# A change to a kernel

A Trainium2 kernel in Tile. Each change is traced through the code before it is run; then its result is given, and at the end why.

## The inputs

From the reference program:

~~~python
D_MODEL = 1024
BATCH = 1
SEQ = 256
DEPTH = 2
N_MEM = 256
POOL_WIDTH = 256
POOL_GROUPS = 4
POOL_GROUP_DIM = POOL_WIDTH // POOL_GROUPS
POOL_WINDOWS = (2, 4, 8, 16)
DA_HEADS = 4
DA_HEAD_DIM = 64
DA_V_DIM = 2 * DA_HEAD_DIM
DA_WIDTH = DA_HEADS * DA_V_DIM
CA_HEADS = 4
CA_HEAD_DIM = 64
CA_WIDTH = CA_HEADS * CA_HEAD_DIM
IN_SPLITS = (POOL_WIDTH, POOL_WIDTH + DA_WIDTH, POOL_WIDTH + 2 * DA_WIDTH, POOL_WIDTH + 3 * DA_WIDTH)
IN_WIDTH = POOL_WIDTH + 3 * DA_WIDTH + CA_WIDTH
N_BRANCH = 3
D_FF = 2816
ROPE_THETA = 500000.0
ROPE_DIM = DA_HEAD_DIM // 4
Q_BLOCK = 128
NORM_EPS = 1e-6
LAMBDA_STD = 0.1
kernel_name = "hybrid_pool_diffattn_memxattn_macaron_encoder"
_drawn_inputs = setup_inputs
def setup_inputs(seed: int = 0) -> dict:
    key = jax.random.key(seed)
    ks = jax.random.split(key, 32)
    f32 = jnp.float32
    def nrm(k, shape, fan_in):
        return jax.random.normal(k, shape, f32) * (fan_in ** -0.5)
    def gain(k, shape):
        return 1.0 + 0.05 * jax.random.normal(k, shape, f32)
    L, D = DEPTH, D_MODEL
    return {
        "x": jax.random.normal(ks[0], (BATCH, SEQ, D), f32),
        "mem": jax.random.normal(ks[1], (BATCH, N_MEM, D), f32),
        "positions": jnp.broadcast_to(jnp.arange(SEQ, dtype=jnp.int32), (BATCH, SEQ)),
        "ffn1_pre_g": gain(ks[2], (L, D)),
        "ffn1_w_up": nrm(ks[3], (L, D, 2 * D_FF), D),
        "ffn1_w_down": nrm(ks[4], (L, D_FF, D), D_FF),
        "ffn1_post_g": gain(ks[5], (L, D)),
        "mix_pre_g": gain(ks[6], (L, D)),
        "w_in": nrm(ks[7], (L, D, IN_WIDTH), D),
        "pool_w": nrm(ks[8], (L, POOL_GROUPS, POOL_GROUP_DIM, POOL_GROUP_DIM), POOL_GROUP_DIM),
        "pool_scale": gain(ks[9], (L, POOL_WIDTH)),
        "da_lambda_q1": LAMBDA_STD * jax.random.normal(ks[10], (L, DA_HEAD_DIM), f32),
        "da_lambda_k1": LAMBDA_STD * jax.random.normal(ks[11], (L, DA_HEAD_DIM), f32),
        "da_lambda_q2": LAMBDA_STD * jax.random.normal(ks[12], (L, DA_HEAD_DIM), f32),
        "da_lambda_k2": LAMBDA_STD * jax.random.normal(ks[13], (L, DA_HEAD_DIM), f32),
        "da_subln_g": gain(ks[14], (L, DA_V_DIM)),
        "mem_norm_g": gain(ks[15], (L, D)),
        "w_mem_kv": nrm(ks[16], (L, D, 2 * CA_WIDTH), D),
        "w_gate": nrm(ks[17], (L, D, N_BRANCH * D), D),
        "b_gate": 0.01 * jax.random.normal(ks[18], (L, N_BRANCH * D), f32),
        "w_br_pool": nrm(ks[19], (L, POOL_WIDTH, D), POOL_WIDTH),
        "w_br_da": nrm(ks[20], (L, DA_WIDTH, D), DA_WIDTH),
        "w_br_ca": nrm(ks[21], (L, CA_WIDTH, D), CA_WIDTH),
        "w_out": nrm(ks[22], (L, D, D), D),
        "mix_post_g": gain(ks[23], (L, D)),
        "ffn2_pre_g": gain(ks[24], (L, D)),
        "ffn2_w_up": nrm(ks[25], (L, D, 2 * D_FF), D),
        "ffn2_w_down": nrm(ks[26], (L, D_FF, D), D_FF),
        "ffn2_post_g": gain(ks[27], (L, D)),
    }
def setup_inputs(seed=0):
    import zlib
    import numpy as np
    out = dict(_drawn_inputs(seed))
    spreads = {}
    factors = {}
    for name, (base, spread) in spreads.items():
        noise = np.random.default_rng([zlib.crc32(name.encode()), seed]).standard_normal(out[name].shape)
        drawn = base * np.exp(spread * noise) if base else spread * noise
        out[name] = __import__('jax').numpy.asarray(drawn.astype(out[name].dtype))
    for name, factor in factors.items():
        out[name] = (out[name] * factor).astype(out[name].dtype)
    return out
~~~

## The kernel

This version passes the check below. Parts that the changes do not touch are left out, as marked.

~~~python
import math
from contextlib import ExitStack
import concourse.bass as bass
import concourse.tile as tile
from concourse import mybir
from concourse.masks import make_identity
from concourse._compat import with_exitstack
F32 = mybir.dt.float32
F32R = mybir.dt.float32r
BF16 = mybir.dt.bfloat16
I32 = mybir.dt.int32
AF = mybir.ActivationFunctionType
ALU = mybir.AluOpType
AX = mybir.AxisListType
P = 128
D = 1024
KT = D // P
S = 256
DEPTH = 2
D_FF = 2816
NUP = D_FF // P
NPR = NUP // 2
EPS = 1e-6
MAGIC = 12582912.0
TURN = 6.283185
HEADS = 4
QSCALE = 64 ** -0.5
WARM = 11
FINE = 5
T_DOWN = 26
T_UP = 36
T_ROPE = 13
T_SC = (242, 336)
T_KT = (200, 222)
T_DA = (186, 210, 278, 302)
T_PV = (193, 218, 285, 310)
T_LN = (232, 324)
T_CA = (372, 396)
T_CAV = (391, 402)
N_CST = 2 * S + 16 + 80
@with_exitstack
def encoder_kernel(ctx, tc, x_d, xt_d, mem_d, memt_d, pos_d, w_d, gains_d, cols_d, lamv_d, poolw_d, cst_d, out_d):
    nc = tc.nc
    PSUM = bass.MemoryType.PSUM
    const = ctx.enter_context(tc.tile_pool(name="const", bufs=1))
    rawp = ctx.enter_context(tc.tile_pool(name="rawp", bufs=3))
    wts = ctx.enter_context(tc.tile_pool(name="wts", bufs=5))
    xts = ctx.enter_context(tc.tile_pool(name="xts", bufs=2))
    hids = ctx.enter_context(tc.tile_pool(name="hids", bufs=12))
    mixp = ctx.enter_context(tc.tile_pool(name="mixp", bufs=1))
    s4 = ctx.enter_context(tc.tile_pool(name="s4", bufs=2))
    s2 = ctx.enter_context(tc.tile_pool(name="s2", bufs=5))
    gbp = ctx.enter_context(tc.tile_pool(name="gbp", bufs=2))
    small = ctx.enter_context(tc.tile_pool(name="small", bufs=8))
    accp = ctx.enter_context(tc.tile_pool(name="accp", bufs=4, space=PSUM))
    mmp = ctx.enter_context(tc.tile_pool(name="mmp", bufs=2, space=PSUM))
    def acc_bank():
        return accp.tile([P, 512], F32, name="acc")
    def ma_bank():
        return mmp.tile([P, 512], F32, name="ma")
    def mb_bank():
        return mmp.tile([P, 512], F32, name="mb")
    def t2(shape=(P, 512), dt=F32):
        return s2.tile(list(shape), dt, name="s2")
    def sm(n):
        return small.tile([P, n], F32, name="sm")
    x = [const.tile([P, D], F32, name=f"x{c}") for c in range(2)]
    def load_x(c):
        for b in range(2):
            fs = slice(b * 512, (b + 1) * 512)
            nc.sync.dma_start(out=x[c][:, fs], in_=x_d[c * P:(c + 1) * P, fs])
    def gain(row):
        g = gbp.tile([P, D], F32, name="gain")
        nc.sync.dma_start(out=g, in_=gains_d[row].partition_broadcast(P))
        return g
    nxt = [0, 0]
    first_low, first_high = [], []
    raws = []
    fine = [0]
    def load_unit(parts=1):
        raw = rawp.tile([P, 2048], F32, name="raw")
        n = 2048 // parts
        for i in range(parts):
            nc.sync.dma_start(out=raw[:, i * n:(i + 1) * n], in_=w_d[nxt[0]][:, i * n:(i + 1) * n])
        nxt[0] += 1
        raws.append(raw)
    def next_unit():
        parts = 4 if fine[0] > 0 else 2
        fine[0] -= 1
        if not raws:
            load_unit()
        raw = raws.pop(0)
        h = wts.tile([P, 2048], F32R, name="wh")
        l = wts.tile([P, 2048], F32R, name="wl")
        n = 2048 // parts
        for s in range(parts):
            cs = slice(s * n, (s + 1) * n)
            high = nc.scalar.copy(out=h[:, cs], in_=raw[:, cs])
            low = nc.vector.tensor_tensor(out=l[:, cs], in0=raw[:, cs], in1=h.bitcast(F32)[:, cs], op=ALU.subtract)
            if nxt[1] < 2:
                first_low.append(low)
                first_high.append(high)
        nxt[1] += 1
        return h, l
    mhalf = const.tile([P, 4], F32, name="mhalf")
    nc.gpsimd.memset(mhalf, -0.5)
    ident = const.tile([P, P], F32, name="ident")
    make_identity(nc, ident)
    def issue_after(late, early):
        for i in late:
            tc.add_manual_dep(i.ins, early.ins.name, mybir.DependencyInfo(mybir.DependencyClass.NoSync, mybir.DependencyReason.DATA),
                              reason="issue order")
    def in_order(ins):
        for early, late in zip(ins, ins[1:]):
            issue_after([late], early)
    def rsqrt(v, n, r=None):
        r = sm(n) if r is None else r
        nc.gpsimd.tensor_tensor(out=r, in0=v, in1=mhalf[:, :n], op=ALU.pow)
        return r
    def rstd_of(halves, fold=1.0, between=None, into=None, listed=False):
        s, sq = sm(2), []
        for i, h in enumerate(halves):
            junk = small.tile([P, 512], BF16, name="junk", bufs=2)
            sq.append(nc.scalar.activation(out=junk, in_=h, func=AF.Square, scale=fold / 32.0, accum_out=s[:, i:i + 1]))
        v = sm(1)
        var = nc.vector.tensor_scalar(out=v, in0=s[:, 0:1], scalar1=s[:, 1:2], scalar2=fold * fold * EPS, op0=ALU.add, op1=ALU.add)
        if between:
            between(var)
        r = rsqrt(v, 1, into)
        return (var, sq) if listed else r
    def split(ps, h, l):
        high = nc.scalar.copy(out=h, in_=ps)
        return high, nc.vector.tensor_tensor(out=l, in0=ps, in1=h.bitcast(F32), op=ALU.subtract)
    def halves(t):
        return [t[:, 0:512], t[:, 512:1024]]
    def xt_pair():
        t = xts.tile([P, 2, 2, KT, P], F32R, name="xhl")
        return t[:, 0], t[:, 1], t.rearrange("p s c k t -> p (s c) k t")
    def gained_split(out, src, col):
        high = nc.scalar.activation(out=out[0], in_=src, func=AF.Copy, scale=col)
        return high, nc.vector.scalar_tensor_tensor(out=out[1], in0=src, scalar=col, in1=out[0].bitcast(F32), op0=ALU.mult, op1=ALU.subtract)
    def load_tokens(c, b):
        t = hids.tile([P, 4, P], F32, name="hid")
        nc.sync.dma_start(out=t, in_=xt_d[c][:, b * 512:(b + 1) * 512].rearrange("p (k t) -> p k t", t=P))
        return t
    def first_tokens(c, b, t, xx):
        cols = [3 * DEPTH + 4 * b + k for k in range(4)]
        return [gained_split((xx[0][:, c, 4 * b + k, :], xx[1][:, c, 4 * b + k, :]), t[:, k, :], colt[:, cols[k]:cols[k] + 1]) for k in range(4)]
    def pre_norm(c, src, g, xx):
        xh, xl, _ = xx
        xn = s4.tile([P, D], F32, name="s4")
        def gained(var):
            for b in range(2):
                fs = slice(b * 512, (b + 1) * 512)
                issue_after([nc.vector.tensor_tensor(out=xn[:, fs], in0=src[b], in1=g[:, fs], op=ALU.mult)], var)
        r = rstd_of(src, 1.0, gained)
        for b in range(2):
            fs = slice(b * 512, (b + 1) * 512)
            nc.vector.tensor_scalar(out=xn[:, fs], in0=xn[:, fs], scalar1=r, scalar2=None, op0=ALU.mult)
        def turn():
            tps = []
            for b in range(2):
                ps = mb_bank()
                for k in range(4):
                    i = 4 * b + k
                    tps.append(nc.tensor.transpose(out=ps[:, k * P:(k + 1) * P], in_=xn[:, i * P:(i + 1) * P], identity=ident))
                pv = ps.rearrange("p (k t) -> p k t", t=P)
                split(pv, xh[:, c, b * 4:b * 4 + 4, :], xl[:, c, b * 4:b * 4 + 4, :])
            return tps
        return turn
    def post_norm(c, banks, g, half_step):
        ts = [t2(), t2()]
        def gained(var):
            for b in range(2):
                nc.vector.tensor_tensor(out=ts[b], in0=banks[b], in1=g[:, b * 512:(b + 1) * 512], op=ALU.mult)
        r = rstd_of(banks, 2.0 if half_step else 1.0, gained)
        for b in range(2):
            fs = slice(b * 512, (b + 1) * 512)
            nc.vector.scalar_tensor_tensor(out=x[c][:, fs], in0=ts[b], scalar=r, in1=x[c][:, fs], op0=ALU.mult, op1=ALU.add)
    def mm3(out, pairs, first=True, last=True):
        n = 3 * len(pairs)
        done = []
        i = 0
        for (ah, al), (bh, bl) in pairs:
            for lhsT, rhs in ((ah, bh), (ah, bl), (al, bh)):
                done.append(nc.tensor.matmul(out=out, lhsT=lhsT, rhs=rhs, start=(first and i == 0), stop=(last and i == n - 1)))
                i += 1
        return done
    def kview(w):
        return w[0].rearrange("p (k m) -> p k m", k=KT), w[1].rearrange("p (k m) -> p k m", k=KT)
    def form_a(out, w, ms, xx):
        wh, wl = kview(w)
        return mm3(out, [((wh[:, k, ms], wl[:, k, ms]), (xx[0][:, :, k, :], xx[1][:, :, k, :])) for k in range(KT)])
    def form_a2(out, w, ms, xx):
        wh, wl = kview(w)
        full, low = out, out[:, 0:S]
        for k in range(KT):
            todo = [(full, wh, xx[2][:, :, k, :]), (low, wl, xx[2][:, 0:2, k, :])]
            if k == KT - 1:
                todo.reverse()
            for o, ww, rhs in todo:
                nc.tensor.matmul(out=o, lhsT=ww[:, k, ms], rhs=rhs, start=(k == 0 and o is full), stop=(k == KT - 1 and o is full))
    def form_b(out, w, c, xx):
        wh, wl = kview(w)
        return mm3(out, [((xx[0][:, c, k, :], xx[1][:, c, k, :]), (wh[:, k, :], wl[:, k, :])) for k in range(KT)])
    def half_b(w, i, c, xx):
        wh, wl = (t.rearrange("p (k m) -> p k m", k=4) for t in w)
        return [((xx[0][:, c, 4 * i + k, :], xx[1][:, c, 4 * i + k, :]), (wh[:, k, :], wl[:, k, :])) for k in range(4)]
    def form_b2(out, lo, hi, c, xx):
        return mm3(out, half_b(lo, 0, c, xx) + half_b(hi, 1, c, xx))
    def rows_chunk(c, banks, todo, lhs_of, first, last):
        done = []
        for b in range(2):
            fs = slice(b * 512, (b + 1) * 512)
            for (w, kk) in todo:
                wh = w[0].rearrange("p (k m) -> p k m", k=2)
                wl = w[1].rearrange("p (k m) -> p k m", k=2)
                for k in range(2):
                    ah, al = lhs_of(c, kk, k)
                    for i, (a, ww) in enumerate(((ah, wh), (ah, wl), (al, wh))):
                        done.append(nc.tensor.matmul(
                            out=banks[b], lhsT=a, rhs=ww[:, k, fs],
                            start=(kk == first and k == 0 and i == 0),
                            stop=(kk == last and k == 1 and i == 2),
                        ))
        return done
    def tail(banks, todo, lhs_of, first, last, g_post, half_step, finish, between):
        for c in range(2):
            if banks[c] is None:
                banks[c] = [acc_bank(), acc_bank()]
            done = rows_chunk(c, banks[c], todo, lhs_of, first, last)
            if c == 0:
                between()
            if c == 1 and tps:
                issue_after(tps, done[T_DOWN])
            post_norm(c, banks[c], g_post, half_step)
            tps = finish(c)
        return tps
    def ffn(i, xx, late, g_post, finish, ahead, raw_rstd=None):
        fine[0] = FINE
        hid = {}
        acc = [[None, None], [None, None]]
        def hid_pair(p):
            hid[p] = (hids.tile([P, 2, 2, P], F32R, name="hid"), hids.tile([P, 2, 2, P], F32R, name="hid"))
            return hid[p]
        def lhs_of(c, kk, k):
            return hid[kk][0][:, c, k, :], hid[kk][1][:, c, k, :]
        def down(p):
            w = next_unit()
            if p == 0:
                for c in range(2):
                    acc[c] = [acc_bank(), acc_bank()]
            for c in range(2):
                rows_chunk(c, acc[c], [(w, p)], lhs_of, 0, NPR - 1)
        pending = []
        def flush():
            while pending:
                pending.pop(0)()
        def up(p, c, ws, bank=ma_bank):
            ps = bank()
            now = form_b2(ps, ws[0], ws[1], c, xx)
            flush()
            swiglu(p, c, ps)
            return now
        def up_first(p, ws):
            banks = [ma_bank(), ma_bank()]
            for i, w in enumerate(ws):
                for c in range(2):
                    mm3(banks[c], half_b(w, i, c, xx), i == 0, i == 1)
            for c in range(2):
                swiglu(p, c, banks[c])
        def swiglu(p, c, ps):
            sg = t2((P, 2, P))
            gate, value = (ps[:, 256 * j:256 * j + 256].rearrange("p (u m) -> p u m", u=2) for j in range(2))
            hn = t2((P, 2, P))
            if raw_rstd:
                nc.scalar.activation(out=sg, in_=gate, func=AF.Silu, scale=raw_rstd[c])
                nc.vector.scalar_tensor_tensor(out=hn, in0=value, scalar=raw_rstd[c], in1=sg, op0=ALU.mult, op1=ALU.mult)
            else:
                nc.scalar.activation(out=sg, in_=gate, func=AF.Silu)
                nc.vector.tensor_tensor(out=hn, in0=value, in1=sg, op=ALU.mult)
            def turn():
                tp = mb_bank()
                for u in range(2):
                    nc.tensor.transpose(out=tp[:, u * P:(u + 1) * P], in_=hn[:, u, :], identity=ident)
                tv = tp[:, 0:256].rearrange("p (u t) -> p u t", u=2)
                split(tv, hid[p][0][:, c], hid[p][1][:, c])
            pending.append(turn)
        def up2(p, u):
            w = next_unit()
            banks = [ma_bank(), mb_bank()]
            for i in range(2):
                form_a2(banks[i], w, slice(i * P, (i + 1) * P), xx)
            flush()
            t = t2()
            for i in range(2):
                half = t[:, i * S:(i + 1) * S]
                nc.scalar.copy(out=half, in_=banks[i][:, S:2 * S])
                nc.vector.tensor_tensor(out=half, in0=banks[i][:, 0:S], in1=half, op=ALU.add)
            nc.scalar.activation(out=t[:, 0:S], in_=t[:, 0:S], func=AF.Silu)
            nc.vector.tensor_tensor(out=t[:, 0:S], in0=t[:, 0:S], in1=t[:, S:2 * S], op=ALU.mult)
            split(t[:, 0:S].rearrange("p (c t) -> p c t", c=2), hid[p][0][:, :, u, :], hid[p][1][:, :, u, :])
        ws = [(next_unit(), next_unit()) for _ in range(1 if raw_rstd else 2)]
        if raw_rstd:
            hs, ls = first_high, first_low
            (ha, la), (hb, lb), (hc, lc), (hd, ld) = (zip(*late[c, b]) for b in range(2) for c in range(2))
            in_order([*ha, *hs[0:4], *hb, *hc, hs[4], hs[5], *hd, *hs[6:8]])
            in_order([*la, *ls[0:4], *lb, *lc, ls[4], ls[5], *ld, *ls[6:8]])
            ws.append((next_unit(), next_unit()))
            for c in range(2):
                rstd_of(halves(x[c]), 1.0, None, raw_rstd[c])
        for p in range(2):
            hid_pair(p)
        if raw_rstd:
            up_first(0, ws[0])
            for c in range(2):
                up(1, c, ws[1], acc_bank)
        else:
            done = []
            for c in range(2):
                for p in range(2):
                    done += up(p, c, ws[p])
            issue_after(late, done[T_UP])
        for p in range(2, NPR):
            hid_pair(p)
            if raw_rstd:
                w2 = (next_unit(), next_unit())
                for c in range(2):
                    up(p, c, w2)
            else:
                for u in range(2):
                    up2(p, u)
            if p - 2 <= NPR - 4:
                down(p - 2)
            if p == 4:
                ahead()
        todo = [(next_unit(), p) for p in range(NPR - 3, NPR)]
        return tail(acc, todo, lhs_of, 0, NPR - 1, g_post, True, finish, flush)
    cst = const.tile([P, N_CST], F32, name="cst")
    colt = const.tile([P, DEPTH * 3 + KT + DEPTH * KT], F32, name="colt")
    rst = const.tile([P, 2], F32, name="rst")
    rmem = const.tile([P, 2], F32, name="rmem")
    lamt = const.tile([P, DEPTH * 2], F32, name="lamt")
    lams = const.tile([P, DEPTH * 2], F32, name="lams")
    lamc = const.tile([P, DEPTH], F32, name="lamc")
    gsub = const.tile([P, DEPTH], F32, name="gsub")
    csd = const.tile([P, 2, 16], F32, name="csd")
    snd = const.tile([P, 2, 16], F32, name="snd")
    lam_init = [0.8 - 0.6 * math.exp(-0.3 * l) for l in range(DEPTH)]
    def setup():
# ... lines 351 to 353 left out
        pos_i = const.tile([P, 2], I32, name="pos_i")
# ... lines 355 to 366 left out
        pb = const.tile([P, 2, 16], BF16, name="pb")
# ... lines 368 to 377 left out
        def fract(t, tm):
            nc.vector.tensor_scalar(out=tm, in0=t, scalar1=MAGIC, scalar2=None, op0=ALU.add)
            nc.vector.tensor_scalar(out=tm, in0=tm, scalar1=-MAGIC, scalar2=None, op0=ALU.add)
            nc.vector.tensor_tensor(out=t, in0=t, in1=tm, op=ALU.subtract)
        fract(prf, tmp)
        turns = const.tile([P, 32], F32, name="turns")
# ... lines 384 to 387 left out
        tv = turns.rearrange("p (z c f) -> p z c f", z=2, c=2)
# ... lines 389 to 391 left out
        nc.vector.tensor_copy(out=csd[:, :, 8:16], in_=csd[:, :, 0:8])
    def preload(func, after):
        t = sm(1)
        i = nc.scalar.activation(out=t, in_=mhalf[:, 0:1], func=func)
        if after is not None:
            issue_after([i], after)
        return i
    def softmax_exp(banks, z):
        mx = sm(4)
        for m, b in enumerate(banks):
# ... lines 402 to 414 left out
    def lambdas():
        nc.scalar.activation(out=lamt, in_=lams, func=AF.Exp)
        for l in range(DEPTH):
            nc.vector.tensor_scalar(out=lamc[:, l:l + 1], in0=lamt[:, 2 * l:2 * l + 1], scalar1=lamt[:, 2 * l + 1:2 * l + 2],
                                    scalar2=lam_init[l], op0=ALU.subtract, op1=ALU.add)
            g = nc.vector.tensor_scalar(out=gsub[:, l:l + 1], in0=colt[:, l * 3 + 2:l * 3 + 3], scalar1=1.0 - lam_init[l], scalar2=None, op0=ALU.mult)
            issue_after([g], first_low[3])
        nc.vector.tensor_scalar(out=lamc, in0=lamc, scalar1=-1.0, scalar2=None, op0=ALU.mult)
    def transposed(a, ins):
        tp = mb_bank()
        for hh in range(2):
            for kt in range(2):
                i = hh * 2 + kt
                ins.append(nc.tensor.transpose(out=tp[:, i * P:(i + 1) * P], in_=a[:, hh, kt * P:(kt + 1) * P], identity=ident))
        at = t2((P, 2, 2, P))
        nc.scalar.copy(out=at.rearrange("p h k q -> p (h k q)"), in_=tp)
        return at
    def mem_scale():
        for c in range(2):
            m = []
            for b in range(2):
                t = hids.tile([P, 512], F32, name="hid")
                nc.sync.dma_start(out=t, in_=mem_d[c * P:(c + 1) * P, b * 512:(b + 1) * 512])
                m.append(t)
            rstd_of(m, 1.0, None, rmem[:, c:c + 1])
    def mem_gain(l):
        mm = xt_pair()
        for b in range(4):
            t = hids.tile([P, 2, 2, P], F32, name="hid")
            nc.sync.dma_start(out=t, in_=memt_d[:, b * 512:(b + 1) * 512].rearrange("p (k c t) -> p k c t", k=2, c=2))
            for i in range(2):
                k = 2 * b + i
                col = 3 * DEPTH + KT + KT * l + k
                gained_split((mm[0][:, :, k, :], mm[1][:, :, k, :]), t[:, i], colt[:, col:col + 1])
        return mm
    def mix(l, xx, late, mm, finish):
        fine[0] = FINE
        if l == 0:
            lambdas()
        colb = l * 3
        qkT = wts.tile([P, 2, 2, HEADS, P], F32, name="wh")
        qT, kT = qkT[:, 0], qkT[:, 1]
        kv = wts.tile([P, 2048], F32, name="wl")
        v = kv[:, 0:1024].rearrange("p (c m) -> p c m", c=2)
        qc = kv[:, 1024:1536].rearrange("p (t s) -> p t s", t=2)
        kc = kv[:, 1536:2048].rearrange("p (t s) -> p t s", t=2)
        vc = mixp.tile([P, 2, S], F32, name="vc")
        up = mixp.tile([P, 2, S + 16], F32, name="up")
        pooled = mixp.tile([P, 2, S], F32, name="pooled")
        pw = mixp.tile([P, 2, P], F32, name="pw")
        nc.sync.dma_start(out=pw, in_=poolw_d[l])
        ws = [next_unit() for _ in range(4)]
        done, wait = [], []
        for c in range(2):
            qk = s4.tile([P, D], F32, name="s4")
            for p in range(2):
                ps = ma_bank()
                now = form_b2(ps, ws[2 * p], ws[2 * p + 1], c, xx)
                done += now
                if c == 0 and p == 1:
                    issue_after(late, done[T_UP])
                issue_after(wait, now[T_ROPE])
                wait = []
                nc.scalar.copy(out=qk[:, p * 512:(p + 1) * 512], in_=ps)
# ... lines 479 to 485 left out
            for dst, off in ((qT, 0), (kT, 512)):
                tp = mb_bank()
                for h in range(HEADS):
                    wait.append(nc.tensor.transpose(out=tp[:, h * P:(h + 1) * P], in_=qk[:, off + h * P:off + (h + 1) * P], identity=ident))
                nc.scalar.copy(out=dst[:, c], in_=tp.rearrange("p (h t) -> p h t", h=HEADS))
        ws = [next_unit() for _ in range(2)]
        fill, placed = [], []
        def place(at):
            placed.append((at, []))
            return placed[-1][1]
        for c in range(2):
            ps = ma_bank()
            now = form_b2(ps, ws[0], ws[1], c, xx)
            fill += now
            issue_after(wait, now[T_ROPE])
            wait = []
            nc.scalar.copy(out=v[:, c, :], in_=ps)
        w = next_unit()
        ps = ma_bank()
# ... lines 505 to 508 left out
        nc.scalar.copy(out=up[:, :, 8:S + 8], in_=ps.rearrange("p (t s) -> p t s", t=2))
        w = next_unit()
        ps = ma_bank()
        for t in range(2):
            fill += form_a(ps[:, t * S:(t + 1) * S], w, slice(t * P, (t + 1) * P), xx)
        nc.scalar.copy(out=qc.rearrange("p t s -> p (t s)"), in_=ps)
        def da_scores(c, ins):
            scores = [(acc_bank(), acc_bank()) for _ in range(2)]
            for h in range(HEADS):
                for m in range(2):
                    rs = slice(64 * m, 64 * m + 64)
                    ins.append(nc.tensor.matmul(out=scores[h // 2][m][:, h % 2 * S:(h % 2 + 1) * S], lhsT=qT[rs, c, h, :], rhs=kT[rs, :, h, :],
                                                start=True, stop=True))
            return scores
# ... lines 523 to 544 left out
        def da_norm(c, ob):
            ss = sm(4)
            for h in range(HEADS):
                junk = small.tile([P, 512], BF16, name="junk", bufs=2)
# ... lines 549 to 563 left out
        ws = [next_unit() for _ in range(2)]
        for c in range(2):
# ... lines 566 to 572 left out
            for t in range(2):
                wait.append(nc.tensor.transpose(out=tp[:, t * P:(t + 1) * P], in_=kt[:, t, :], identity=ident))
            nc.scalar.copy(out=kc[:, :, c * P:(c + 1) * P], in_=tp[:, 0:S].rearrange("p (t j) -> p t j", t=2))
        yh, yl, _ = xt_pair()
# ... lines 577 to 604 left out
        W = S + 16
        pa = s4.tile([P, 2, W], F32, name="s4")
        pb = s4.tile([P, 2, W], F32, name="s4")
# ... lines 608 to 618 left out
        ps = mb_bank()
# ... lines 620 to 628 left out
        for br in range(3):
            bias = gain(l * 10 + 7 + br)
            for b in range(2):
                lo, hi = next_unit(), next_unit()
                for c in range(2):
                    ps = ma_bank()
                    fill += form_b2(ps, lo, hi, c, xx)
                    gt = hids.tile([P, 512], F32, name="hid")
                    nc.vector.tensor_tensor(out=gt, in0=ps, in1=bias[:, b * 512:(b + 1) * 512], op=ALU.add)
                    gates[br, b, c] = gt
        for at, ins in placed:
# ... lines 640 to 649 left out
        ws = [(next_unit(), next_unit()) for _ in range(2)]
        spans = [(0, 2), (2, 6), (6, 8)]
        def merged(b, c):
# ... lines 653 to 664 left out
            nc.vector.tensor_tensor(out=ts[0], in0=ts[0], in1=ts[2], op=ALU.add)
            def turn():
                tp = mb_bank()
                for k in range(4):
                    nc.tensor.transpose(out=tp[:, k * P:(k + 1) * P], in_=ts[0][:, k * P:(k + 1) * P], identity=ident)
                tv = tp.rearrange("p (k t) -> p k t", k=4)
                split(tv, mg[0][:, c, 4 * b:4 * b + 4, :], mg[1][:, c, 4 * b:4 * b + 4, :])
# ... lines 672 to 676 left out
        def lhs_of(c, kk, k):
            return mg[0][:, c, 2 * kk + k, :], mg[1][:, c, 2 * kk + k, :]
        g_post = gain(l * 10 + 4)
        todo = [(next_unit(), i) for i in range(4)]
        return tail([None, None], todo, lhs_of, 0, 3, g_post, False, finish, turns.pop(0))
    stages = []
# ... lines 683 to 685 left out
    cur = xt_pair()
# ... lines 687 to 696 left out
    warm = s2.tile([P, 512], BF16, name="s2")
    nc.vector.memset(warm, 0.0)
    wb = acc_bank()
    for _ in range(WARM):
        nc.tensor.matmul(out=wb, lhsT=warm[:, 0:P], rhs=warm, start=True, stop=True)
    late = {cb: first_tokens(*cb, xt[cb], cur) for cb in ((0, 0), (1, 0), (0, 1), (1, 1))}
    for i, (kind, l, row) in enumerate(stages):
        nx = {}
        def finish(c):
            if i + 1 == len(stages):
                for b in range(2):
                    fs = slice(b * 512, (b + 1) * 512)
                    nc.sync.dma_start(out=out_d[c * P:(c + 1) * P, fs], in_=x[c][:, fs])
                return []
            if c == 0:
                nx["xx"] = xt_pair()
                nx["g"] = gain(stages[i + 1][1] * 10 + stages[i + 1][2])
            return pre_norm(c, halves(x[c]), nx["g"], nx["xx"])()
        if kind == "ffn":
            def ahead():
                if i == 0:
                    setup()
                    mem_scale()
                if row == 0:
                    nx["mem"] = mem_gain(l)
            late = ffn(i, cur, late, gain(l * 10 + row + 1), finish, ahead, [rst[:, c:c + 1] for c in range(2)] if i == 0 else None)
        else:
            late = mix(l, cur, late, mem, finish)
        cur, mem = nx.get("xx"), nx.get("mem")
def _constants(np):
    c = np.zeros((P, N_CST), np.float32)
    pos = np.arange(S)
    for gi, w in enumerate((2, 4, 8, 16)):
        cnt = np.clip(pos + w // 2, 0, S) - np.clip(pos - w // 2, 0, S)
        rows = slice(64 * (gi % 2), 64 * (gi % 2) + 64)
        cols = slice((gi // 2) * S, (gi // 2 + 1) * S)
        c[rows, cols] = (1.0 / cnt).astype(np.float32)
    inv = 500000.0 ** (-np.arange(0, 16, 2) / 16.0)
    c[:, 2 * S:2 * S + 16] = np.tile(inv.astype(np.float32), 2)
    num = 0x28BE60DB9391054A7F09D5F47D4D377
    bits = 124
    rest = num
    for j in range(5):
        top = rest.bit_length()
        sh = max(top - 12, 0)
        piece = rest >> sh
        c[:, 2 * S + 16 + 16 * j:2 * S + 32 + 16 * j] = np.float32(math.ldexp(piece, sh - bits))
        rest -= piece << sh
    return c
def _pack(a, np):
    L = DEPTH
    units = []
    def cols(w, idx):
        units.append(np.ascontiguousarray(w[:, idx].reshape(KT, P, 256).transpose(1, 0, 2)).reshape(P, 2048))
    def wide(w, idx):
        both = w[:, idx].reshape(2, 4, P, 512).transpose(0, 2, 1, 3)
        units.extend(np.ascontiguousarray(both[i]).reshape(P, 2048) for i in range(2))
    def rows(w, j):
        units.append(np.ascontiguousarray(w[256 * j:256 * (j + 1)].reshape(2, P, D).transpose(1, 0, 2)).reshape(P, 2048))
    def ffn(up, down, first):
        for p in range(NPR):
            if p < 2 or first:
                wide(up, np.r_[256 * p:256 * p + 256, D_FF + 256 * p:D_FF + 256 * p + 256])
            else:
                for i in (2 * p, 2 * p + 1):
                    cols(up, np.r_[P * i:P * i + P, D_FF + P * i:D_FF + P * i + P])
            if 0 <= p - 2 <= NPR - 4:
                rows(down, p - 2)
        for p in range(NPR - 3, NPR):
            rows(down, p)
    for l in range(L):
        ffn(a["ffn1_w_up"][l], a["ffn1_w_down"][l], l == 0)
        wi = a["w_in"][l]
        for s in (256, 768, 1280):
            wide(wi, slice(s, s + 512))
        for s in (0, 1792):
            cols(wi, slice(s, s + 256))
        wide(a["w_mem_kv"][l], slice(0, 512))
        for i in range(6):
            wide(a["w_gate"][l], slice(512 * i, 512 * i + 512))
        br = np.concatenate([a["w_br_pool"][l], a["w_br_da"][l], a["w_br_ca"][l]], axis=0)
        for i in range(2):
# ... lines 779 to 783 left out
def kernel(**inputs):
# ... lines 785 to 788 left out
    L = DEPTH
    norms = ("ffn1_pre_g", "ffn1_post_g", "mix_pre_g", "mem_norm_g", "mix_post_g", "ffn2_pre_g", "ffn2_post_g")
    gains = np.concatenate([np.concatenate([np.stack([a[n][l] for n in norms]), a["b_gate"][l].reshape(3, D)]) for l in range(L)])
    cols = []
# ... lines 793 to 795 left out
    cols = np.ascontiguousarray(np.concatenate(cols, axis=0).T)
# ... lines 797 to 801 left out
    arrays = {
        "x": np.ascontiguousarray(a["x"][0]),
        "xt": np.ascontiguousarray(a["x"][0].reshape(2, P, KT, P).transpose(0, 3, 2, 1)).reshape(2, P, D),
        "mem": np.ascontiguousarray(a["mem"][0]),
        "memt": np.ascontiguousarray(a["mem"][0].reshape(S, KT, P).transpose(2, 1, 0)).reshape(P, KT * S),
        "pos": np.ascontiguousarray(a["positions"].reshape(2, P).T),
        "w": _pack(a, np),
        "gains": gains,
        "cols": cols,
        "lamv": lamv,
        "poolw": poolw,
        "cst": _constants(np),
    }
    nc = bacc.Bacc("TRN2", target_bir_lowering=False, num_devices=1)
    args = [nc.dram_tensor(f"in_{n}", v.shape, mybir.dt.from_np(v.dtype), kind="ExternalInput").ap() for n, v in arrays.items()]
    out = nc.dram_tensor("out", (S, D), F32, kind="ExternalOutput").ap()
    with tile.TileContext(nc) as tc:
        encoder_kernel(tc, *args, out)
    r = run_bass_kernel_spmd(nc, [{f"in_{n}": v for n, v in arrays.items()}], core_ids=[0])
    return np.asarray(r.results[0]["out"]).reshape(1, S, D)
~~~

## The check

Each version is built for the chip and then run in the instruction-level simulator with its race detector on. The run must end, and the outputs must be finite and agree with the reference within bounds. A version can fail by a data race, a semaphore race, a deadlock, NaN or inf, wrong values, a read of memory that it has not written, or a refusal by the build. The simulator fills memory that was never written with NaN and refuses most reads of bytes that still belong to an earlier tile. Tile gives a tile its slot at its first write; tiles of one tag take their slots in the order in which the code first writes them, while other ready work may be reordered; a deadlock over slots is found when the kernel is built. The race detector takes semaphore waits and drains, with what follows from them, as order. Queue order serves between TensorE's matmuls and transposes, except in the row-tile case below; on another engine it does not order a compute instruction's write after an earlier compute instruction's read, whatever the distance. It also counts as data races, when nothing orders them, two engines on one PSUM bank and 32-partition quadrant, reads included; two matmuls from different row tiles of one tiling mode into one bank and quadrant; and two Pool instructions in which different Q7 cores both read or both write the same 16 partitions, the cores being counted from each operand's start partition. A wait on an engine's compute instruction covers its earlier compute instructions. Most reads of SBUF or PSUM bytes last written under another tensor's name are refused, padding included.

## Change 1, to the kernel above

~~~diff
--- before.py
+++ after.py
@@ -31,6 +31,10 @@
 T_UP = 36
 T_ROPE = 13
 T_SC = (242, 336)
+PLAN = [[(t[0], int(t[1:])) for t in plan.split()] for plan in (
+    "u2 d0 u3 d1 u4 d2 u5 d3 u6 d4 u7 d5 u8 d6 u9 d7 u10",
+    "s0 d0 u3 d1 u4 d2 g5 d3 d4 u7 d5 u8 d6 u9 d7 u10",
+)]
 T_KT = (200, 222)
 T_DA = (186, 210, 278, 302)
 T_PV = (193, 218, 285, 310)
@@ -43,13 +47,12 @@
     nc = tc.nc
     PSUM = bass.MemoryType.PSUM
     const = ctx.enter_context(tc.tile_pool(name="const", bufs=1))
-    rawp = ctx.enter_context(tc.tile_pool(name="rawp", bufs=3))
+    rawp = ctx.enter_context(tc.tile_pool(name="rawp", bufs=5))
     wts = ctx.enter_context(tc.tile_pool(name="wts", bufs=5))
     xts = ctx.enter_context(tc.tile_pool(name="xts", bufs=2))
     hids = ctx.enter_context(tc.tile_pool(name="hids", bufs=12))
-    mixp = ctx.enter_context(tc.tile_pool(name="mixp", bufs=1))
     s4 = ctx.enter_context(tc.tile_pool(name="s4", bufs=2))
-    s2 = ctx.enter_context(tc.tile_pool(name="s2", bufs=5))
+    s2 = ctx.enter_context(tc.tile_pool(name="s2", bufs=8))
     gbp = ctx.enter_context(tc.tile_pool(name="gbp", bufs=2))
     small = ctx.enter_context(tc.tile_pool(name="small", bufs=8))
     accp = ctx.enter_context(tc.tile_pool(name="accp", bufs=4, space=PSUM))
@@ -84,12 +87,11 @@
             nc.sync.dma_start(out=raw[:, i * n:(i + 1) * n], in_=w_d[nxt[0]][:, i * n:(i + 1) * n])
         nxt[0] += 1
         raws.append(raw)
-    def next_unit():
-        parts = 4 if fine[0] > 0 else 2
-        fine[0] -= 1
+    def next_raw():
         if not raws:
             load_unit()
-        raw = raws.pop(0)
+        return raws.pop(0)
+    def split_unit(raw, parts):
         h = wts.tile([P, 2048], F32R, name="wh")
         l = wts.tile([P, 2048], F32R, name="wl")
         n = 2048 // parts
@@ -102,6 +104,10 @@
                 first_high.append(high)
         nxt[1] += 1
         return h, l
+    def next_unit():
+        parts = 4 if fine[0] > 0 else 2
+        fine[0] -= 1
+        return split_unit(next_raw(), parts)
     mhalf = const.tile([P, 4], F32, name="mhalf")
     nc.gpsimd.memset(mhalf, -0.5)
     ident = const.tile([P, P], F32, name="ident")
@@ -146,7 +152,7 @@
     def first_tokens(c, b, t, xx):
         cols = [3 * DEPTH + 4 * b + k for k in range(4)]
         return [gained_split((xx[0][:, c, 4 * b + k, :], xx[1][:, c, 4 * b + k, :]), t[:, k, :], colt[:, cols[k]:cols[k] + 1]) for k in range(4)]
-    def pre_norm(c, src, g, xx):
+    def pre_norm(c, src, g, xx, keep):
         xh, xl, _ = xx
         xn = s4.tile([P, D], F32, name="s4")
         def gained(var):
@@ -166,6 +172,9 @@
                     tps.append(nc.tensor.transpose(out=ps[:, k * P:(k + 1) * P], in_=xn[:, i * P:(i + 1) * P], identity=ident))
                 pv = ps.rearrange("p (k t) -> p k t", t=P)
                 split(pv, xh[:, c, b * 4:b * 4 + 4, :], xl[:, c, b * 4:b * 4 + 4, :])
+                if keep is not None:
+                    keep[c, b] = t2()
+                    nc.scalar.copy(out=keep[c, b], in_=ps)
             return tps
         return turn
     def post_norm(c, banks, g, half_step):
@@ -236,15 +245,16 @@
             post_norm(c, banks[c], g_post, half_step)
             tps = finish(c)
         return tps
-    def ffn(i, xx, late, g_post, finish, ahead, raw_rstd=None):
+    def ffn(i, xx, late, kept, g_post, finish, ahead, raw_rstd=None):
         fine[0] = FINE
         hid = {}
         acc = [[None, None], [None, None]]
-        def hid_pair(p):
-            hid[p] = (hids.tile([P, 2, 2, P], F32R, name="hid"), hids.tile([P, 2, 2, P], F32R, name="hid"))
-            return hid[p]
         def lhs_of(c, kk, k):
             return hid[kk][0][:, c, k, :], hid[kk][1][:, c, k, :]
+        pending = []
+        def flush(leave=0):
+            while len(pending) > leave:
+                pending.pop(0)()
         def down(p):
             w = next_unit()
             if p == 0:
@@ -252,56 +262,128 @@
                     acc[c] = [acc_bank(), acc_bank()]
             for c in range(2):
                 rows_chunk(c, acc[c], [(w, p)], lhs_of, 0, NPR - 1)
-        pending = []
-        def flush():
-            while pending:
-                pending.pop(0)()
+                flush(1 - c)
+        def turned(hn, c, ps):
+            def turn():
+                tp = mb_bank()
+                n = 2 * len(ps)
+                for u in range(n):
+                    nc.tensor.transpose(out=tp[:, u * P:(u + 1) * P], in_=hn[:, u * P:(u + 1) * P], identity=ident)
+                for j, p in enumerate(ps):
+                    if p not in hid:
+                        hid[p] = (hids.tile([P, 2, 2, P], F32R, name="hid"), hids.tile([P, 2, 2, P], F32R, name="hid"))
+                    tv = tp[:, j * S:(j + 1) * S].rearrange("p (u t) -> p u t", u=2)
+                    split(tv, hid[p][0][:, c], hid[p][1][:, c])
+            pending.append(turn)
+        def swiglu(p, c, ps):
+            sg, hn = t2((P, S)), t2((P, S))
+            if raw_rstd:
+                nc.scalar.activation(out=sg, in_=ps[:, 0:S], func=AF.Silu, scale=raw_rstd[c])
+                nc.vector.scalar_tensor_tensor(out=hn, in0=ps[:, S:2 * S], scalar=raw_rstd[c], in1=sg, op0=ALU.mult, op1=ALU.mult)
+            else:
+                nc.scalar.activation(out=sg, in_=ps[:, 0:S], func=AF.Silu)
+                nc.vector.tensor_tensor(out=hn, in0=ps[:, S:2 * S], in1=sg, op=ALU.mult)
+            turned(hn, c, [p])
         def up(p, c, ws, bank=ma_bank):
             ps = bank()
             now = form_b2(ps, ws[0], ws[1], c, xx)
             flush()
             swiglu(p, c, ps)
             return now
+        def up_both(p):
+            ws = (next_unit(), next_unit())
+            for c in range(2):
+                up(p, c, ws)
+        def product(out, at, w, first=True, last=True):
+            wv = [t.rearrange("p (k m) -> p k m", k=4) for t in w]
+            return mm3(out, [(at(k), (wv[0][:, k, :], wv[1][:, k, :])) for k in range(4)], first, last)
+        def tokens(c, b):
+            return lambda k: (xx[0][:, c, 4 * b + k, :], xx[1][:, c, 4 * b + k, :])
+        def add(out, a, b):
+            nc.vector.tensor_tensor(out=out, in0=a, in1=b, op=ALU.add)
+        if kept:
+            sums = xts.tile([P, 2, 4 * 4, P], F32R, name="xhl")
+            def summed(j):
+                return lambda k: (sums[:, 0, 4 * j + k, :], sums[:, 1, 4 * j + k, :])
+        def token_sums():
+            a11, a12, a21, a22 = (kept[c, b] for c in range(2) for b in range(2))
+            s1 = t2()
+            nc.vector.tensor_tensor(out=s1, in0=a22, in1=a21, op=ALU.subtract)
+            nc.vector.tensor_tensor(out=a21, in0=a11, in1=a21, op=ALU.subtract)
+            nc.vector.scalar_tensor_tensor(out=a11, in0=s1, scalar=-1.0, in1=a11, op0=ALU.mult, op1=ALU.subtract)
+            nc.vector.scalar_tensor_tensor(out=a12, in0=a11, scalar=-1.0, in1=a12, op0=ALU.mult, op1=ALU.subtract)
+            for j, t in enumerate((s1, a11, a21, a12)):
+                split(t.rearrange("p (k t) -> p k t", t=P), sums[:, 0, 4 * j:4 * j + 4, :], sums[:, 1, 4 * j:4 * j + 4, :])
+        def group(p, start):
+            def turn(c, value, gate):
+                nc.scalar.activation(out=gate, in_=gate, func=AF.Silu)
+                nc.vector.scalar_tensor_tensor(out=value, in0=value, scalar=-1.0, in1=gate, op0=ALU.mult, op1=ALU.mult)
+                turned(value, c, [p, p + 1])
+            if start:
+                ws = (next_unit(), next_unit())
+                done = up(p, 0, ws, acc_bank)
+                w11, w21 = next_raw(), next_raw()
+                a, e = ma_bank(), ma_bank()
+                done += product(a, tokens(0, 0), split_unit(w11, 2))
+                done += product(e, tokens(0, 1), split_unit(w21, 2))
+                issue_after(late, done[T_UP])
+                s, g0 = t2(), t2()
+                nc.scalar.copy(out=s, in_=a)
+                add(g0, s, e)
+                up(p, 1, ws, acc_bank)
+                p += 1
+                token_sums()
+                w12, w22 = next_raw(), next_raw()
+            else:
+                w11, w12, w22, w21 = (next_raw() for _ in range(4))
+                a = ma_bank()
+                product(a, tokens(0, 0), split_unit(w11, 2))
+                flush()
+                s = t2()
+                nc.scalar.copy(out=s, in_=a)
+            add(w11, w11, w12)
+            d = mb_bank()
+            product(d, summed(0), split_unit(w11, 2))
+            flush()
+            add(w11, w11, w22)
+            add(w12, w12, w22)
+            b = mb_bank()
+            product(b, summed(1), split_unit(w11, 2))
+            u2, u3 = t2(), t2()
+            add(u2, s, b)
+            c = ma_bank()
+            product(c, summed(2), split_unit(w12, 2))
+            add(u3, u2, c)
+            add(u2, u2, d)
+            if not start:
+                e, g0 = ma_bank(), s
+                product(e, tokens(0, 1), split_unit(w21, 2))
+                add(g0, s, e)
+            v1 = t2()
+            add(v1, u3, d)
+            add(w21, w21, w11)
+            g = ma_bank()
+            if start:
+                product(g, tokens(1, 1), split_unit(w21, 2))
+                add(u3, u3, g)
+                turn(1, v1, u3)
+            f = mb_bank()
+            product(f, summed(3), split_unit(w22, 2))
+            add(u2, u2, f)
+            turn(0, u2, g0)
+            if not start:
+                product(g, tokens(1, 1), split_unit(w21, 2))
+                add(u3, u3, g)
+                turn(1, v1, u3)
         def up_first(p, ws):
             banks = [ma_bank(), ma_bank()]
-            for i, w in enumerate(ws):
+            for j, w in enumerate(ws):
                 for c in range(2):
-                    mm3(banks[c], half_b(w, i, c, xx), i == 0, i == 1)
+                    mm3(banks[c], half_b(w, j, c, xx), j == 0, j == 1)
             for c in range(2):
                 swiglu(p, c, banks[c])
-        def swiglu(p, c, ps):
-            sg = t2((P, 2, P))
-            gate, value = (ps[:, 256 * j:256 * j + 256].rearrange("p (u m) -> p u m", u=2) for j in range(2))
-            hn = t2((P, 2, P))
-            if raw_rstd:
-                nc.scalar.activation(out=sg, in_=gate, func=AF.Silu, scale=raw_rstd[c])
-                nc.vector.scalar_tensor_tensor(out=hn, in0=value, scalar=raw_rstd[c], in1=sg, op0=ALU.mult, op1=ALU.mult)
-            else:
-                nc.scalar.activation(out=sg, in_=gate, func=AF.Silu)
-                nc.vector.tensor_tensor(out=hn, in0=value, in1=sg, op=ALU.mult)
-            def turn():
-                tp = mb_bank()
-                for u in range(2):
-                    nc.tensor.transpose(out=tp[:, u * P:(u + 1) * P], in_=hn[:, u, :], identity=ident)
-                tv = tp[:, 0:256].rearrange("p (u t) -> p u t", u=2)
-                split(tv, hid[p][0][:, c], hid[p][1][:, c])
-            pending.append(turn)
-        def up2(p, u):
-            w = next_unit()
-            banks = [ma_bank(), mb_bank()]
-            for i in range(2):
-                form_a2(banks[i], w, slice(i * P, (i + 1) * P), xx)
-            flush()
-            t = t2()
-            for i in range(2):
-                half = t[:, i * S:(i + 1) * S]
-                nc.scalar.copy(out=half, in_=banks[i][:, S:2 * S])
-                nc.vector.tensor_tensor(out=half, in0=banks[i][:, 0:S], in1=half, op=ALU.add)
-            nc.scalar.activation(out=t[:, 0:S], in_=t[:, 0:S], func=AF.Silu)
-            nc.vector.tensor_tensor(out=t[:, 0:S], in0=t[:, 0:S], in1=t[:, S:2 * S], op=ALU.mult)
-            split(t[:, 0:S].rearrange("p (c t) -> p c t", c=2), hid[p][0][:, :, u, :], hid[p][1][:, :, u, :])
-        ws = [(next_unit(), next_unit()) for _ in range(1 if raw_rstd else 2)]
         if raw_rstd:
+            ws = [(next_unit(), next_unit())]
             hs, ls = first_high, first_low
             (ha, la), (hb, lb), (hc, lc), (hd, ld) = (zip(*late[c, b]) for b in range(2) for c in range(2))
             in_order([*ha, *hs[0:4], *hb, *hc, hs[4], hs[5], *hd, *hs[6:8]])
@@ -309,31 +391,20 @@
             ws.append((next_unit(), next_unit()))
             for c in range(2):
                 rstd_of(halves(x[c]), 1.0, None, raw_rstd[c])
-        for p in range(2):
-            hid_pair(p)
-        if raw_rstd:
             up_first(0, ws[0])
             for c in range(2):
                 up(1, c, ws[1], acc_bank)
-        else:
-            done = []
-            for c in range(2):
-                for p in range(2):
-                    done += up(p, c, ws[p])
-            issue_after(late, done[T_UP])
-        for p in range(2, NPR):
-            hid_pair(p)
-            if raw_rstd:
-                w2 = (next_unit(), next_unit())
-                for c in range(2):
-                    up(p, c, w2)
+        for n, (what, p) in enumerate(PLAN[bool(kept)]):
+            if what == "d":
+                down(p)
+            elif what == "u":
+                up_both(p)
             else:
-                for u in range(2):
-                    up2(p, u)
-            if p - 2 <= NPR - 4:
-                down(p - 2)
-            if p == 4:
+                group(p, what == "s")
+            if not kept and n == 5:
                 ahead()
+        if kept:
+            ahead()
         todo = [(next_unit(), p) for p in range(NPR - 3, NPR)]
         return tail(acc, todo, lhs_of, 0, NPR - 1, g_post, True, finish, flush)
     cst = const.tile([P, N_CST], F32, name="cst")
@@ -458,10 +529,8 @@
         v = kv[:, 0:1024].rearrange("p (c m) -> p c m", c=2)
         qc = kv[:, 1024:1536].rearrange("p (t s) -> p t s", t=2)
         kc = kv[:, 1536:2048].rearrange("p (t s) -> p t s", t=2)
-        vc = mixp.tile([P, 2, S], F32, name="vc")
-        up = mixp.tile([P, 2, S + 16], F32, name="up")
-        pooled = mixp.tile([P, 2, S], F32, name="pooled")
-        pw = mixp.tile([P, 2, P], F32, name="pw")
+        held = rawp.tile([P, 2048], F32, name="raw")
+        vc, up, pooled, pw = (held[:, a:b].rearrange("p (t s) -> p t s", t=2) for a, b in ((0, 512), (512, 1056), (1056, 1568), (1568, 1824)))
         nc.sync.dma_start(out=pw, in_=poolw_d[l])
         ws = [next_unit() for _ in range(4)]
         done, wait = [], []
@@ -700,6 +769,7 @@
     for _ in range(WARM):
         nc.tensor.matmul(out=wb, lhsT=warm[:, 0:P], rhs=warm, start=True, stop=True)
     late = {cb: first_tokens(*cb, xt[cb], cur) for cb in ((0, 0), (1, 0), (0, 1), (1, 1))}
+    kept = None
     for i, (kind, l, row) in enumerate(stages):
         nx = {}
         def finish(c):
@@ -710,8 +780,9 @@
                 return []
             if c == 0:
                 nx["xx"] = xt_pair()
+                nx["kept"] = {} if stages[i + 1][0] == "ffn" else None
                 nx["g"] = gain(stages[i + 1][1] * 10 + stages[i + 1][2])
-            return pre_norm(c, halves(x[c]), nx["g"], nx["xx"])()
+            return pre_norm(c, halves(x[c]), nx["g"], nx["xx"], nx["kept"])()
         if kind == "ffn":
             def ahead():
                 if i == 0:
@@ -719,10 +790,10 @@
                     mem_scale()
                 if row == 0:
                     nx["mem"] = mem_gain(l)
-            late = ffn(i, cur, late, gain(l * 10 + row + 1), finish, ahead, [rst[:, c:c + 1] for c in range(2)] if i == 0 else None)
+            late = ffn(i, cur, late, kept, gain(l * 10 + row + 1), finish, ahead, [rst[:, c:c + 1] for c in range(2)] if i == 0 else None)
         else:
             late = mix(l, cur, late, mem, finish)
-        cur, mem = nx.get("xx"), nx.get("mem")
+        cur, mem, kept = nx.get("xx"), nx.get("mem"), nx.get("kept")
 def _constants(np):
     c = np.zeros((P, N_CST), np.float32)
     pos = np.arange(S)
@@ -748,20 +819,34 @@
     units = []
     def cols(w, idx):
         units.append(np.ascontiguousarray(w[:, idx].reshape(KT, P, 256).transpose(1, 0, 2)).reshape(P, 2048))
+    def block(w, half, col):
+        units.append(np.ascontiguousarray(w[512 * half:512 * half + 512, col:col + 512].reshape(4, P, 512).transpose(1, 0, 2)).reshape(P, 2048))
     def wide(w, idx):
-        both = w[:, idx].reshape(2, 4, P, 512).transpose(0, 2, 1, 3)
-        units.extend(np.ascontiguousarray(both[i]).reshape(P, 2048) for i in range(2))
+        both = w[:, idx]
+        for half in range(2):
+            block(both, half, 0)
     def rows(w, j):
         units.append(np.ascontiguousarray(w[256 * j:256 * (j + 1)].reshape(2, P, D).transpose(1, 0, 2)).reshape(P, 2048))
     def ffn(up, down, first):
-        for p in range(NPR):
-            if p < 2 or first:
-                wide(up, np.r_[256 * p:256 * p + 256, D_FF + 256 * p:D_FF + 256 * p + 256])
+        def pair(p):
+            wide(up, np.r_[256 * p:256 * p + 256, D_FF + 256 * p:D_FF + 256 * p + 256])
+        if first:
+            pair(0)
+            pair(1)
+        for what, p in PLAN[not first]:
+            if what == "d":
+                rows(down, p)
+            elif what == "u":
+                pair(p)
             else:
-                for i in (2 * p, 2 * p + 1):
-                    cols(up, np.r_[P * i:P * i + P, D_FF + P * i:D_FF + P * i + P])
-            if 0 <= p - 2 <= NPR - 4:
-                rows(down, p - 2)
+                gate = 256 * p + 256 * (what == "s")
+                value = D_FF + gate
+                order = [(0, gate), (0, value), (1, value), (1, gate)]
+                if what == "s":
+                    pair(p)
+                    order.insert(1, order.pop())
+                for half, col in order:
+                    block(up, half, col)
         for p in range(NPR - 3, NPR):
             rows(down, p)
     for l in range(L):
@@ -812,7 +897,7 @@
         "poolw": poolw,
         "cst": _constants(np),
     }
-    nc = bacc.Bacc("TRN2", target_bir_lowering=False, num_devices=1)
+    nc = bacc.Bacc("TRN2", target_bir_lowering=False, num_devices=1, dynamic_dma_scratch_size=1024)
     args = [nc.dram_tensor(f"in_{n}", v.shape, mybir.dt.from_np(v.dtype), kind="ExternalInput").ap() for n, v in arrays.items()]
     out = nc.dram_tensor("out", (S, D), F32, kind="ExternalOutput").ap()
     with tile.TileContext(nc) as tc:
~~~

### Trace

1. The hunks in order.
 - `PLAN`: two work lists, shared by host and kernel.
 - Pools: `rawp` 3→5 (8 KiB slots), `mixp` removed, `s2` 5→8 (2 KiB slots).
 - `next_unit` is cut into `next_raw` and `split_unit`.
 - `pre_norm` gains `keep`, four `s2` tiles copied from the transpose banks.
 - `ffn`: `form_a2` work gives way to `group`, seven products on `ma`/`mb`/`acc` banks; `sums` takes an `xhl` slot; hidden pairs appear inside `turned`.
 - `mix`: `vc`, `up`, `pooled`, `pw` become views of one `raw` tile.
 - Stage loop: `kept` is passed along.
 - `_pack`: unit order follows `PLAN`.
 - `Bacc`: `dynamic_dma_scratch_size=1024`.

2. SBUF space, in bytes per partition. Raw 40960, wts 2·5·8192 = 81920, xts 32768, hids 24576, s4 8192, s2 16384, gbp 8192, sm 256 and junk 2048 make 215296. Printed const tiles, each rounded up to 32 B: 8192+32+512+2432+128+192+256+32+64+128 = 11968. The sum is 227264, plus any const tiles from left-out lines of `setup`. The Trainium skill's SBUF page gives 224 KiB active, of which 16 KiB is descriptor scratch. With scratch 1024 the limit is about 228,200, so about 930 remain. The old version used 227264 − (16384+6144−7296) = 212032 against about 212,800, so about 800 remained. Any hidden tiles fitted in about 800 and therefore fit in about 930. The printed DMAs all use `nc.sync`, so no printed line needs the Pool descriptor rings. Space closes by 128 bytes of added margin.

3. `held` ranges: 0–512 (2·256), 512–1056 (2·272), 1056–1568, 1568–1824. They are disjoint and inside 2048. The first write is the `pw` DMA; the copy into `up[:, :, 8:S + 8]` is printed. The edge fill of `up` and writers of `vc` and `pooled` fall in left-out lines, which the diff leaves unchanged. Columns 1824–2047 have no view, so nothing reads them through these names. Raw slots in `mix`: one held, four streaming.

4. Does host order match `next_raw` order? With `kept` empty: pairs 0 and 1, then `u2 d0 u3 d1 … u10`; the kernel takes `ws[0]`, `ws[1]`, then the same list. For `s0` the host emits pair 0, then `order`. `order.insert(1, order.pop())` gives (0,gate),(1,gate),(0,value),(1,value), and the kernel reads w11, w21, then w12, w22. For `g5` the order is (0,gate),(0,value),(1,value),(1,gate), and the kernel reads w11, w12, w22, w21. Gate columns are 256..767 for `s0` (pairs 1, 2) and 1280..1791 for `g5` (pairs 5, 6). Downs d0..d7 plus the last three cover 0..10. Order agrees.

5. Does the algebra give gate and value? s1 = a22−a21; a21' = a11−a21; a11' = −s1−a11 = a21−a22−a11; a12' = a11+a22−a21−a12. Each old value is read before its overwrite. Weights: T1 = w11+w12, T2 = T1+w22, T3 = w12+w22, and w21' = w21+T2.
 u2 = a11·w11 + a11'·T2 + s1·T1 + a12'·w22 = −(a11·w12 + a12·w22). That is minus value, tokens 0.
 u3 before g = (a21−a22)·w11 − a22·(w12+w22). v1 = u3+d = −(a21·w12 + a22·w22), minus value, tokens 1. u3+g = a21·w11 + a22·w21, gate, tokens 1. g0 = a11·w11 + a12·w21.
 `turn` multiplies by −1.0, so the signs come out. The unpacking `for c … for b` gives (0,0),(0,1),(1,0),(1,1), which matches a11, a12, a21, a22. The kept tiles are already normalised and transposed, as lhsT needs.

6. Overwrites of raw weights: `split_unit(w11, 2)` is read by Scalar and Vector, then `add(w11, w11, w12)` writes. Tile's access history gives write-after-read waits, same-engine ones included. In the second `split_unit`, h and l are fresh tiles. w11 is held at T2 until `add(w21, w21, w11)`. Closed.

7. Operand legality. `add(u2, s, b)`, `add(u3, u2, c)`, `add(v1, u3, d)` and `add(g0, s, e)` each read one PSUM tensor at most. Products are 128×512 outputs, one bank, with twelve matmuls and one `start`. `turned` with two pairs fills exactly 512 columns.

8. `s2` slots at `s0`, eight in all. Four kept, sg0, hn0 make 6; sg0 ends with hn0's multiply. s and g0 give 7 live. In `up(p, 1)` the `flush` transposes hn0 before sg1 and hn1 are written: 4+s+g0+sg1+hn1 = 8. Then s1: sg1 is gone, 8 again. a22 ends after s1 and the rest after the splits into `sums`, so u2, u3, v1 find slots. Exactly full, with each release ahead in code.

9. Can the `late` edge close a cycle with that? `issue_after(late, done[T_UP])`: `done` has 24+12+12 = 48 entries, and index 36 is the first matmul of e. The kept copies for tokens 1 need these late transposes, and sg0 needs those copies to take their slots first. Entry 36 needs w21's split, an `ma` bank, and tokens 0 only. The two `ma` banks for a and e need no copy out of each other, so no `s2` tile stands before entry 36. `up(p, 0)` fills an `acc` bank freed by `post_norm(0)`. No cycle.

10. PSUM order: mb runs tp0, d, tp1, b, f. d lives to v1 while tp1 and b share the other bank, and f follows. In `s0`, ma runs a, e, c, g. In `g5` it runs a, c, e, g, with s copied out of a and u3 taken from c first. Nothing waits on a later tile. `down(0)` takes four acc banks after both `swiglu` reads.

11. `xhl` has two slots: current xx and `sums`. `sums` last serves in `g5`; only then does `ahead()` call `mem_gain`, which takes that slot. The next xx takes the current one after u10's matmuls. After `mix`, `sums` needs a slot of the finished stage, which does not depend on this stage. Is `sums` fully written? j = 0..3 fills 16 blocks in both halves before `product(d, summed(0), …)`.

12. `hid`: pairs 3,4,5,6 live around `g5` use 8 of 12 slots; near the end pairs 8,9,10 plus four `mem_gain` tiles use 10. `flush(1 - c)` in `down` turns the pending products before the `down` that reads them: d0 flushes both for pairs 1, 2, then d1 reads. For pair 10, `between` flushes in `tail` after token half 0, whose own turn ran in `up(10, 1)`.

13. Weighing. Slot counts and the algebra close, and the space change ends with slightly more room than before. Left-out lines of `mix` may touch the moved views, but no printed line contradicts them. The riskiest new access is kept/`s2` at exactly eight live slots, closed by the `flush()` in `up` before `swiglu`. Error growth from sums of blocks should stay small with the high/low split. The expectation is a pass.

Verdict before the run: it passes the check (chance of passing: 85 in 100).

### Result

The version passed the check. It also gave the right result on a Trainium2 chip.

## Why change 1 passed

A near version deadlocked:

~~~text
DeadlockException: Deadlock detected!
Tile gain_4786 (needed by I-4787, InstDMACopy from kernel.py::77) is waiting for a slot of tag 'gain' (without tag= or offset=, a tile's tag is its name) of pool 'gbp' (bufs=2); all of that tag's slots are held by gain_3335, gain_4669.
Tile wh_3541 (needed by I-3543, InstTensorCopy from kernel.py::100) is waiting for a slot of tag 'wh' (without tag= or offset=, a tile's tag is its name) of pool 'wts' (bufs=5); all of that tag's slots are held by wh_3367, wh_3379, wh_3420, wh_3496, wh_3521.
[cut]
~~~

From that version to this one (the hunks that bear on the fault; 2 others are left out):

~~~diff
--- before.py
+++ after.py
@@ -315,22 +315,20 @@
             for j, t in enumerate((s1, a11, a21, a12)):
                 split(t.rearrange("p (k t) -> p k t", t=P), sums[:, 0, 4 * j:4 * j + 4, :], sums[:, 1, 4 * j:4 * j + 4, :])
-        def silu(a):
-            g = t2()
-            nc.scalar.activation(out=g, in_=a, func=AF.Silu)
-            return g
         def group(p, start):
-            a = ma_bank()
-            w11 = next_raw()
-            done = product(a, tokens(0, 0), split_unit(w11, 4 if start else 2))
-            flush()
-            s = t2()
-            nc.scalar.copy(out=s, in_=a)
+            def turn(c, value, gate):
+                nc.scalar.activation(out=gate, in_=gate, func=AF.Silu)
+                nc.vector.scalar_tensor_tensor(out=value, in0=value, scalar=-1.0, in1=gate, op0=ALU.mult, op1=ALU.mult)
+                turned(value, c, [p, p + 1])
             if start:
                 ws = (next_unit(), next_unit())
-                done += up(p, 0, ws, acc_bank)
-                w21 = next_raw()
-                done += product(a, tokens(0, 1), split_unit(w21, 2), False)
+                done = up(p, 0, ws, acc_bank)
+                w11, w21 = next_raw(), next_raw()
+                a, e = ma_bank(), ma_bank()
+                done += product(a, tokens(0, 0), split_unit(w11, 2))
+                done += product(e, tokens(0, 1), split_unit(w21, 2))
                 issue_after(late, done[T_UP])
-                g0 = silu(a)
+                s, g0 = t2(), t2()
+                nc.scalar.copy(out=s, in_=a)
+                add(g0, s, e)
                 up(p, 1, ws, acc_bank)
                 p += 1
~~~

The tightest place is the start of `group` in a later `ffn`. `issue_after(late, done[T_UP])` holds the c = 1 transposes behind matmul 36. The `keep` copies, which need those transposes, come earlier in code order on tag `s2`. Tiles of one tag are first written in code order, so no later `s2` tile can be written until matmul 36 has issued. That matmul must therefore need no later `s2` tile.

Here `done` holds 24 + 12 + 12 entries, and entry 36 opens `product(e, tokens(0, 1), …)`. `a, e = ma_bank(), ma_bank()` gives it its own bank, so it need not wait for a copy into `s`.

The near version's entry 36 (12 + 24) opened `product(a, tokens(0, 1), split_unit(w21, 2), False)`, which adds onto bank `a`. It must wait for `nc.scalar.copy(out=s, in_=a)`, which reads that bank. `s` waits behind the `keep` tiles, they wait for `late`, and `late` waits for entry 36: a cycle.

The printed message names only the `gain_4786` and `wh_3541` waits and is cut, so it does not name this cycle. Those waits are likely consequences. The deciding rule, first writes in code order within a tag, is the stated rule of Tile; the edge is in the code.

The trace in hindsight. The forecast was right. Step 9 decided it: "no `s2` tile stands before entry 36" is exactly the property that the near version lacked, and its index 36 of 48 recounts correctly. The SBUF sum of 227264 bytes, the algebra and the count of eight live `s2` slots also recount. No step that the verdict rests on is found false. Two details are loose and harmless: the seven products of step 1 use only `ma` and `mb` banks (`acc` serves the `up` calls in `group`), and step 11's slot for the next xx holds only where `mem_gain` has taken the slot of `sums`; otherwise that slot is already free after `g5`. Steps 2 and 3 rested partly on left-out lines of `setup` and `mix`, and step 13's view that error growth stays small was a guess. The check settles the fit, the moved views and the error bound, and the result also reports a correct run on the chip.

To carry over. When a manual issue-order edge holds back producers of earlier tiles of a tag, check that the matmul it points at needs no later tile of that tag, including through the bank it accumulates on.
